# A change to a kernel

A Trainium2 kernel in raw Bass. Each change is traced through the code before it is run; then its result is given, and at the end why.

## The inputs

From the reference program:

~~~python
D_MODEL = 1024
BATCH = 1
SEQ = 512
DEPTH = 1
HEAD_DIM = 64
FOX_HEADS = 8
NSA_HEADS = 8
NSA_KV_HEADS = 2
CMP_BLOCK = 32
CMP_STRIDE = 16
CMP_HIDDEN = 256
SLC_BLOCK = 64
SLC_TOPK = 16
WINDOW = 512
Q_BLOCK = 128
N_GROUPS = 4
EXPERTS_PER_GROUP = 4
N_EXPERTS = N_GROUPS * EXPERTS_PER_GROUP
TOP_K_IN_GROUP = 2
D_EXPERT = 512
RMS_EPS = 1e-6
NEG_INF = -1e30
FORCE_SCORE = 1e4
FOX_W = FOX_HEADS * HEAD_DIM
NSA_W = NSA_HEADS * HEAD_DIM
NSA_KV_W = NSA_KV_HEADS * HEAD_DIM
IN_COLS = (FOX_W, FOX_W, FOX_W, FOX_HEADS,
           NSA_W, NSA_KV_W, NSA_KV_W, NSA_KV_W, NSA_KV_W, NSA_KV_W, NSA_KV_W, 3 * NSA_HEADS,
           D_MODEL, D_MODEL)
D_IN = sum(IN_COLS)
A_HEADS = 8
A_HEAD_DIM = 64
A_WIDTH = A_HEADS * A_HEAD_DIM
DECAY_LORA = 64
ICLR_LORA = 64
DECAY_SCALE = 0.6065306597
GN_EPS = 64e-5
B_HEADS = 8
QK_NOPE_DIM = 64
QK_ROPE_DIM = 32
V_HEAD_DIM = 64
Q_LORA_RANK = 256
KV_LORA_RANK = 128
B_WIDTH = B_HEADS * V_HEAD_DIM
ROPE_THETA = 10000.0
NORM_EPS = 1e-6
def setup_inputs(seed=0):
    out = dict(first_inputs(seed))
    for name, value in second_inputs(seed + 1).items():
        if name != "x":
            out[name + "_2"] = value
    return out
def setup_inputs(seed=0):
    import zlib
    import numpy as np
    out = dict(_drawn_inputs(seed))
    spreads = {}
    factors = {'fox_q_g': 6.794,
     'fox_k_g': 3.632,
     'nsa_q_g': 7.496,
     'nsa_k_g': 5.155,
     'b_router': 8.0,
     'b_gate_2': 23.002,
     'k_k_2': 47.704,
     'gn_bias_2': 57.281,
     'g_q_2': 8.0,
     'g_kv_2': 6.847,
     'w0_2': 3.307,
     'w_decay_up_2': 5.807,
     'w_iclr_up_2': 2.775,
     'k_a_2': 8.0,
     'gn_gain_2': 8.0}
    for name, (base, spread) in spreads.items():
        noise = np.random.default_rng([zlib.crc32(name.encode()), seed]).standard_normal(out[name].shape)
        drawn = base * np.exp(spread * noise) if base else spread * noise
        out[name] = __import__('jax').numpy.asarray(drawn.astype(out[name].dtype))
    for name, factor in factors.items():
        out[name] = (out[name] * factor).astype(out[name].dtype)
    return out
~~~

## The kernel

This version passes the check below. Parts that the changes do not touch are left out, as marked.

~~~python
from contextlib import ExitStack
import numpy as np
import concourse.bass as bass
from concourse import mybir
F32 = mybir.dt.float32
BF16 = mybir.dt.bfloat16
U32 = mybir.dt.uint32
I32 = mybir.dt.int32
ALU = mybir.AluOpType
ACT = mybir.ActivationFunctionType
AX = mybir.AxisListType
EPS = 1e-6
# ... lines 13 to 55 left out
    def wait_ge(self, sem, n):
        if self.seen.get(sem.name, 0) < n:
            self.eng.wait_ge(sem, n)
            self.seen[sem.name] = n
    def after(self):
        if self.n:
            self.eng.wait_ge(self.own, self.n)
    def chain(self, f):
        self.after()
        self.n += 1
        return f().then_inc(self.own, 1)
# ... lines 67 to 72 left out
        self.at = {r: 0 for r in rings}
        self.uses = [0] * len(banks)
        self.table = {}
    def take(self, pe, ring, key):
        b = self.rings[ring][self.at[ring] % len(self.rings[ring])]
        self.at[ring] += 1
        assert key not in self.table, key
        self.uses[b] += 1
        self.table[key] = (b, self.uses[b])
        if self.uses[b] > 1:
            pe.wait_ge(self.sfree[b], self.uses[b] - 1)
        return self.banks[b]
    def ap(self, key):
        return self.banks[self.table[key][0]]
    def full(self, key):
        return self.sfull[self.table[key][0]]
    def free(self, key):
        return self.sfree[self.table[key][0]]
    def filled(self, key):
        b, u = self.table[key]
        return self.sfull[b], u
    def drained(self, key):
        b, u = self.table[key]
        return self.sfree[b], u
# ... lines 97 to 99 left out
        self.table, self.before, self.held, self.ends, self.n = {}, {}, {}, {}, 0
# ... lines 101 to 104 left out
        self.before[name], self.held[s] = self.held.get(s), name
        v = self.slots[s][:, 0:k * cols].rearrange("p (k n) -> p k n", n=cols)
        self.table[name] = (s, v, self.count[s])
    def ap(self, name):
        return self.table[name][1]
    def sem(self, name):
        return self.sems[self.table[name][0]]
# ... lines 112 to 119 left out
        self.sem, self.n = sem, 0
# ... lines 121 to 123 left out
def weave(first, second, take=1, of=1):
# ... lines 125 to 133 left out
    for step in range(len(items) + len(stages) - 1):
        for s, stage in enumerate(stages):
# ... lines 136 to 138 left out
def pipe(items, *stages):
    for _ in steps(items, *stages):
        pass
def after_steps(n, g):
    for _ in range(n):
        yield 1
    yield from g
class Place:
    def __init__(self, t, n, at=0):
        self.t, self.n, self.at = t, n, at
    def take(self, *shape):
        k = int(np.prod(shape))
        assert self.at + k <= self.n, (self.at, k, self.n)
        v = self.t[:, self.at:self.at + k]
        self.at += k
        if len(shape) == 2:
            v = v.rearrange("p (a b) -> p a b", b=shape[1])
        if len(shape) == 3:
            v = v.rearrange("p (a b c) -> p a b c", b=shape[1], c=shape[2])
        return v
def bc(ap, n):
    return ap.unsqueeze(len(ap.shape)).to_broadcast([*ap.shape, n])
def mid(ap, n):
    return ap.unsqueeze(1).to_broadcast([ap.shape[0], n, *ap.shape[1:]])
def flat(ap):
    return ap.rearrange("p a b -> p (a b)")
def wcols(w, c0, n, rows=1024):
    return w[0:rows, c0:c0 + n].rearrange("(k p) n -> p k n", p=128)
def build(nc, a, coff, out, xs_dram, ys_dram):
    with ExitStack() as ctx:
        sem = lambda name: ctx.enter_context(nc.semaphore(name))
        pt, vt, st, gt = nc.tensor, nc.vector, nc.scalar, nc.gpsimd
        pe = Eng(nc.tensor, sem("tensor_own"))
        ve = Eng(nc.vector, sem("vector_own"))
        ac = Eng(nc.scalar, sem("scalar_own"))
        po = Eng(nc.gpsimd, sem("gpsimd_own"))
        sy = Eng(nc.sync, sem("sync_own"))
        ncst = sum(v[1] for v in coff.values())
        sb = lambda name, shape, dt=F32: ctx.enter_context(nc.sbuf_tensor(name, shape, dt))
        cst = sb("cst", [128, ncst])
        C = {k: cst[:, o:o + n] for k, (o, n) in coff.items()}
# ... lines 180 to 183 left out
        X = sb("X", [128, 4, 1024])
        HT = sb("HT", [128, 8, 512])
        NW = 3
# ... lines 187 to 192 stand in the diff
        BR = sb("BR", [128, 28])
        SM = sb("SM", [128, 1024])
        ARN = 29050
        AR = sb("AR", [128, ARN])
        banks = [ctx.enter_context(nc.psum_tensor(f"pb{i}", [128, 512], F32))[:, :] for i in range(8)]
        P = Psum(banks, {"S": (0, 1, 2), "T": (3, 4, 5), "O": (6, 7)},
                 [sem(f"bank{i}_full") for i in range(8)], [sem(f"bank{i}_free") for i in range(8)])
# ... lines 200 to 242 left out
        s_yst = [sem(f"expert_rows{i}_stored") for i in range(2)]
        s_sil = sem("expert_gates_ready")
        s_hz = sem("hidden_rows_cleared")
        s_yz = sem("overflow_rows_cleared")
# ... lines 247 to 251 left out
        s_ctl = sem("overflow_counted")
        s_row = sem("rows_of_picks_ready")
# ... lines 254 to 259 stand in the diff
        s_lats = sem("latents_scaled")
        s_ang = sem("angles_ready")
# ... lines 262 to 293 left out
        s_dia = sem("receptance_sums_ready")
        s_drow = sem("block_decays_ready")
# ... lines 296 to 302 stand in the diff
        s_out = sem("rows_stored")
        s_wt = [sem(f"weights{i}_loaded") for i in range(NW + 6)]
        small = Place(SM, 992)
        small_c = Place(SM, 1024, 992)
        smark = small.at
        ALLT = range(4)
        mm = pt.matmul
# ... lines 310 to 344 left out
        for step in range(17):
# ... lines 346 to 383 left out
        def start_sy():
            def rows_in(t):
                nc.sync.dma_start(X[:, t, :], a["x"][0, t * 128:(t + 1) * 128, :]).then_inc(s_x[t], 16)
# ... lines 387 to 397 left out
        def start_po():
# ... lines 399 to 404 left out
            for name, o, n in (("b_forget", 0, 8), ("b_group", 8, 4), ("b_router", 12, 16)):
                gt.dma_start(BR[:, o:o + n], a[name].to_broadcast([128, n])).then_inc(s_rows, 16)
# ... lines 407 to 431 left out
        class Norm:
            def __init__(self, tag, n, gcol, at, junk_at=None, to=HT):
                scr = Place(AR, ARN, at)
                self.tag, self.n, self.gcol, self.to = tag, n, gcol, to
                self.buf = scr.take(2, 1024)
                if junk_at is not None:
                    scr = Place(AR, ARN, junk_at)
                self.junk = scr.take(1024)
                self.ss, self.rs, self.m, self.y = (scr.take(4) for _ in range(4))
            def scale_ac(self, t):
                c = slice(t, t + 1)
                st.activation(self.junk, X[:, t, :], ACT.Square, accum_out=self.ss[:, c]).then_inc(s_square, 1)
                rstd_ac(self.m[:, c], self.y[:, c])
            def scale_ve(self, t, stored=None):
                c = slice(t, t + 1)
                ve.wait_ge(*square_h.nxt())
                rstd_ve(self.rs[:, c], self.ss[:, c], 1024, self.m[:, c], self.y[:, c])
                if t > 1:
                    ve.wait_ge(*P.filled(("norm", self.tag, t - 2, 1)))
                    if stored is not None:
                        ve.wait_ge(stored, 16 * (t // 2))
                ve.after()
                vt.tensor_scalar(self.buf[:, t % 2, :], X[:, t, :], self.rs[:, c], None, ALU.mult).then_inc(s_xn, 1)
            def turn_pe(self, t):
                pe.wait_ge(s_xn, 4 * self.n + t + 1)
                for g in range(2):
                    s = P.take(pe, "T", ("norm", self.tag, t, g))
                    for j in range(4):
                        k = 4 * g + j
                        r = pt.transpose(s[:, j * 128:(j + 1) * 128], self.buf[:, t % 2, k * 128:(k + 1) * 128], ident)
                    r.then_inc(P.full(("norm", self.tag, t, g)), 1)
            def turn_ve(self, t):
                for g in range(2):
                    key = ("norm", self.tag, t, g)
                    ve.wait_ge(*P.filled(key))
                    vt.tensor_tensor(self.to[:, 4 * g:4 * g + 4, t * 128:(t + 1) * 128],
                                     P.ap(key).rearrange("p (k q) -> p k q", q=128),
                                     bc(PT[:, self.gcol + 4 * g:self.gcol + 4 * g + 4], 128),
                                     ALU.mult).then_inc(P.free(key), 1)
            def turned(self, t, e):
                e.wait_ge(*P.drained(("norm", self.tag, t, 0)))
                e.wait_ge(*P.drained(("norm", self.tag, t, 1)))
# ... lines 474 to 519 left out
        class AttendPairs:
# ... lines 521 to 532 left out
            def steps_pe(self, tag, heads, V, biased=True):
# ... lines 534 to 543 left out
                def turn(x):
# ... lines 545 to 574 left out
            def steps_ve(self, tag, bias, gate, fin):
# ... lines 576 to 588 left out
                def turn(x):
# ... lines 590 to 610 left out
            def steps_ac(self, tag, biased=True):
# ... lines 612 to 629 left out
                def turn(x):
                    L, n = (x["i"] + 1) * 128, x["n"]
                    ac.wait_ge(*P.filled(("t", tag, n, 1)))
                    st.copy(self.pT[n % 2][:, 1, 0:L], P.ap(("t", tag, n, 1))[:, 0:L]).then_inc(
                        P.free(("t", tag, n, 1)), 1)
                def spread(x):
                    i = x["i"]
                    if x["p"] == 3:
# ... lines 638 to 641 left out
                        st.copy(self.R, P.ap(("r", tag, i))).then_inc(P.free(("r", tag, i)), 1)
                yield from steps(pairs2, score, None, turn, None, spread)
        def turn4_pe(key, src, n, ring="T"):
            s = P.take(pe, ring, key)
            for j in range(n):
                r = pt.transpose(s[:, j * 128:(j + 1) * 128], src[:, j * 128:(j + 1) * 128], ident)
            r.then_inc(P.full(key), 1)
# ... lines 649 to 653 left out
        ar = Place(AR, ARN)
# ... lines 655 to 674 left out
        def fox_v_ac(t):
            ac.wait_ge(*P.filled(("fox_v", t)))
            st.copy(fv[:, t, :], P.ap(("fox_v", t))).then_inc(P.free(("fox_v", t)), 1)
# ... lines 678 to 748 left out
        def fox_qk_pe():
# ... lines 750 to 755 left out
            pt.transpose(s[0:32, 0:128], flat(cum), ident).then_inc(P.full("cum_t"), 1)
# ... lines 757 to 783 left out
        def fox_bias_po():
# ... lines 785 to 787 left out
            po.wait_ge(s_cst, 64)
            gt.dma_start(flat(bias), ys_dram[0:4, :].rearrange("a b -> (a b)").unsqueeze(0).to_broadcast(
                [128, 4096])).then_inc(s_fb, 16)
            po.chain(lambda: gt.memset(AR[:, 23040:24064], 0.0))
            po.after()
            gt.dma_start(ys_dram[OROW:2944, :].rearrange("(b p) d -> p b d", p=128),
                         AR[:, 23040:24064].unsqueeze(1).to_broadcast([128, 11, 1024])).then_inc(s_yz, 16)
        att = AttendPairs(scr2, small)
        def fox_pe():
            for t in ALLT:
                for tag in ("fq", "fk"):
                    pe.wait_ge(*P.drained(("turn", tag, t)))
# ... lines 800 to 836 left out
        def nsa_pe():
# ... lines 838 to 841 left out
            def turn(t):
# ... lines 843 to 864 left out
        def nsa_ac():
# ... lines 866 to 876 left out
            def compressed(c):
                ac.wait_ge(*P.filled(("nsa_c", c)))
                st.copy(kvT[:, c, :], P.ap(("nsa_c", c))).then_inc(P.free(("nsa_c", c)), 1)
# ... lines 880 to 892 left out
        def nsa_ve():
            heads_ve("nsa_q", "nq", "fk", -0.125)
            for t in ALLT:
                ht4.norm_ve(kvs[t % 2], None, 1.0, ("turn", "nkv", t - 2) if t > 1 else ("turn", "nq", 2 + t))
        def nsa_po():
            po.wait_ge(s_yz, 16)
            for hp in range(2):
                po.wait_ge(*P.drained(("s", "fox", 15, hp)))
            po.chain(lambda: gt.memset(X2[:, :, 511:512], 0.0))
            gt.memset(vbd, 0.0).then_inc(s_z, 1)
# ... lines 903 to 906 left out
                    gt.tensor_scalar(bias[:, h, t * 128:(t + 1) * 128], C["io"], -sl, -sl * 128 * t, ALU.mult,
                                     ALU.add).then_inc(s_nb, 1)
                po.chain(lambda: gt.tensor_scalar(tmpo[:, 32 * h:32 * h + 32], C["io"][:, 0:32], -16.0 * sl, -31.0 * sl,
                                                  ALU.mult, ALU.add))
            po.after()
            for i in ALLT:
                gt.tensor_tensor(cbias[:, i], tmpo.rearrange("p (h n) -> p h n", n=32),
                                 mid(C["cmask"][:, 32 * i:32 * i + 32], 8), ALU.add).then_inc(s_cb, 1)
# ... lines 915 to 1025 left out
        def cmp_ve():
            for c in range(2):
                for g in range(2):
                    for h in range(2):
# ... lines 1030 to 1032 left out
                        vt.tensor_tensor(win[c][:, 8 * h:8 * h + 8, 31 * g:31 * g + 31], xw,
                                         bc(PT[:, o:o + 8], 31), ALU.add).then_inc(s_win, 1)
# ... lines 1035 to 1055 left out
            for i in ALLT:
# ... lines 1057 to 1070 left out
                vt.tensor_tensor(pv, pv, bc(nm8, 32), ALU.subtract).then_inc(s_cmin, 1)
# ... lines 1072 to 1078 left out
                vt.tensor_tensor(pv, pv, bc(ri8b, 32), ALU.mult).then_inc(s_mx, 1)
                yield 1
                ve.wait_ge(*P.filled(("ct", i)))
                vt.tensor_copy(flat(pcT[i % 2]), P.ap(("ct", i))[:, 0:256]).then_inc(P.free(("ct", i)), 1)
# ... lines 1083 to 1106 left out
        def local_pe():
            for t in ALLT:
                for tag in ("nq", "nkv"):
                    pe.wait_ge(*P.drained(("turn", tag, t)))
# ... lines 1111 to 1122 left out
        class Seven:
# ... lines 1124 to 1214 left out
            def first_ac(self, i, before):
# ... lines 1216 to 1218 left out
                st.copy(self.p1[i], P.ap(self.key("x", i))).then_inc(s_first, 1)
# ... lines 1220 to 1222 left out
        ar = Place(AR, ARN, 3 * 4096)
# ... lines 1224 to 1321 left out
        small.at = smark
        lg = small.take(4, 20)
        lgp = [Place(AR, ARN, 25600).take(256)[:, 128 * i:128 * i + 128] for i in range(2)]
        def ffn_norm_pe():
# ... lines 1326 to 1342 left out
            def logits(t):
                pe.wait_ge(*P.drained(("lgp", t)))
                s = P.take(pe, "S", ("lg", t))
                mm(s[:, 0:20], lgp[t % 2], C["eye32"], start=True, stop=True).then_inc(P.full(("lg", t)), 1)
# ... lines 1347 to 1444 left out
        f4, f1 = small.take(4, 4), small.take(4)
        em = small.take(4, 4, 4)
        ein = small.take(4, 4)
        o1, o2, e2 = small.take(4, 4), small.take(4, 4), small.take(4, 4)
# ... lines 1449 to 1457 stand in the diff
        ctli = small.take(1 + OV).bitcast(I32)
        op_ = Place(AR, ARN, 26456)
        ohp, ohb = op_.take(8, CAP), op_.take(8, 16)
        op_ = Place(AR, ARN, 26456)
        op_.take(8 * CAP + 8 * 16)
        e7 = op_.take(OV, 16)
        PO, PM, q_, F_, BK = (op_.take(4, 16) for _ in range(5))
        CN, nov, ovi, ovb = (op_.take(16) for _ in range(4))
# ... lines 1466 to 1471 stand in the diff
            ve.chain(lambda: vt.tensor_reduce(f1, f4, AX.X, ALU.min))
            ve.chain(lambda: vt.tensor_tensor(dst, mid(e4c, 4), bc(f1, 4), ALU.is_equal))
        def route_ve():
# ... lines 1475 to 1482 left out
            vt.tensor_tensor(g1, gl, bc(m1, 4), ALU.subtract).then_inc(s_rt, 1)
# ... lines 1484 to 1492 left out
            vt.reduce_max(m3, e2, AX.X).then_inc(s_rt, 1)
# ... lines 1494 to 1510 left out
            for j in range(2):
                vt.tensor_tensor(ohp[:, 4 * j:4 * j + 4, :], mid(C["io"][:, 0:CAP], 4), bc(pos[:, j, :], CAP),
                                 ALU.is_equal).then_inc(s_oneh, 1)
# ... lines 1514 to 1516 left out
            vt.tensor_copy(slots[0:CAP, :], P.ap("slots")[0:CAP, 0:16]).then_inc(P.free("slots"), 1)
        def weights_ve():
            ve.wait_ge(s_rta, 2)
            ve.chain(lambda: vt.reduce_sum(pg, gx, AX.X))
            ve.chain(lambda: vt.tensor_scalar(ps_, p2, 1.0, None, ALU.add))
            ve.chain(lambda: vt.tensor_tensor(ps_, ps_, pg, ALU.mult))
            ve.chain(lambda: vt.reciprocal(p1, ps_))
# ... lines 1524 to 1529 stand in the diff
                                                         op1=ALU.add))
            ve.chain(lambda: vt.tensor_tensor_scan(ovi, ones16, nov, 0.0, ALU.mult, ALU.add))
            ve.chain(lambda: vt.tensor_tensor(ovb, ovi, nov, ALU.subtract))
            ve.chain(lambda: vt.tensor_tensor(e7, mid(ovi, OV), C["b10"].rearrange("p (b e) -> p b e", e=16), ALU.is_le))
# ... lines 1534 to 1550 left out
            for j, (R_, M_) in enumerate(((PO, M1), (PO, M2), (BK, M1), (BK, M2))):
                ve.chain(lambda: vt.tensor_tensor(PM, R_, M_, ALU.mult))
                ve.chain(lambda: vt.reduce_sum(pb[:, j, :], PM, AX.X))
            ve.chain(lambda: vt.scalar_tensor_tensor(out=rowf, in0=pb[:, 2:4, :], scalar=float(CAP), in1=pb[:, 0:2, :],
                                                     op0=ALU.mult, op1=ALU.add))
# ... lines 1556 to 1563 stand in the diff
                    i = 4 * j + t
                    ve.chain(lambda: vt.tensor_scalar(ohb2[:, i, :], C["io"][:, 0:OV], pb[:, 2 + j, t:t + 1],
                                                      C["token"][:, t:t + 1], ALU.is_equal, ALU.mult))
            ve.after()
            for j in range(2):
                vt.tensor_tensor(ohp2[:, 4 * j:4 * j + 4, :], mid(C["io"], 4), bc(pb[:, j, :], 128),
                                 ALU.is_equal).then_inc(s_oneh, 1)
# ... lines 1571 to 1576 stand in the diff
            ac.wait_ge(s_rt, 2)
            st.activation(p2, m3, ACT.Exp).then_inc(s_rta, 1)
# ... lines 1579 to 1593 left out
        def places_pe():
            pe.wait_ge(s_oneh, 4)
            s = P.take(pe, "T", "slots_over")
            for i in range(8):
                r = mm(s[:, 0:OV], ohp2[:, i, :], ohb2[:, i, :], start=i == 0, stop=i == 7)
            r.then_inc(P.full("slots_over"), 1)
        ar = Place(AR, ARN, 4 * 4096)
# ... lines 1601 to 1606 stand in the diff
        blocks = range(16)
        op_ = Place(AR, ARN, 26112)
# ... lines 1609 to 1629 left out
                vt.tensor_scalar(r_, r_, -PIF, None, ALU.max).then_inc(s_ang, 1)
        def angles_ac():
# ... lines 1632 to 1637 stand in the diff
                for hf in range(2):
                    s = P.take(pe, "T", ("xt", b, hf))
# ... lines 1640 to 1644 left out
            def first_rows(b):
# ... lines 1646 to 1654 left out
            def hidden_turn(b):
# ... lines 1656 to 1662 left out
            def last_rows(b):
# ... lines 1664 to 1668 left out
                r.then_inc(P.full(("gb", b)), 1)
                for n in ("eg", "eu"):
                    W.last((n, b), ("gb", b))
            def down(b):
# ... lines 1673 to 1680 left out
                r.then_inc(P.full(("ya", b)), 1)
# ... lines 1682 to 1687 left out
                r.then_inc(P.full(("yb", b)), 1)
                W.last(("ed", b), ("yb", b))
            for step in range(18):
                for stage, b in ((turn, step), (first_rows, step - 1), (hidden_turn, step - 2), (last_rows, step - 1),
                                 (down, step - 2)):
                    if 0 <= b < 16:
                        stage(b)
                    if stage is hidden_turn and step == 4:
# ... lines 1696 to 1701 stand in the diff
                    key = ("xt", b, hf)
                    ve.wait_ge(*P.filled(key))
                    if b > 1:
                        ve.wait_ge(*P.filled(("gb", b - 2)))
                    vt.tensor_tensor(XT[b % 2][:, 4 * hf:4 * hf + 4, :],
                                     P.ap(key).rearrange("p (k q) -> p k q", q=128)[:, :, 0:CAP],
                                     bc(PT[:, 8 + 4 * hf:12 + 4 * hf], CAP), ALU.mult).then_inc(P.free(key), 1)
            def first_rows(b):
# ... lines 1710 to 1715 left out
            def last_rows(b):
                ve.wait_ge(s_sil, 2 * b + 2)
                ve.wait_ge(*P.filled(("gb", b)))
                vt.tensor_tensor(hb[b % 2][64:128, 0:256], P.ap(("gb", b))[64:128, 0:256], sil[b % 2][64:128, 0:256],
# ... lines 1720 to 1725 stand in the diff
            for step in range(18):
                for stage, b in ((turn, step), (first_rows, step - 1), (last_rows, step - 1), (down, step - 2)):
                    if 0 <= b < 16:
                        stage(b)
# ... lines 1730 to 1732 left out
                    if stage is turn and step == 5:
                        places_end_ve()
                    if stage is turn and step == 6:
# ... lines 1736 to 1741 stand in the diff
                if b > 1:
                    ac.wait_ge(*P.drained(("ga", b - 2)))
                st.activation(sil[b % 2][0:64, :], P.ap(("ga", b))[64:128, :], ACT.Silu).then_inc(s_sil, 1)
            def hidden_turn(b):
                ac.wait_ge(*P.filled(("ht", b)))
                if b > 1:
                    ac.wait_ge(*P.filled(("yb", b - 2)))
                st.activation(hT[b % 2], P.ap(("ht", b)).rearrange("p (k q) -> p k q", q=128),
                              ACT.Copy).then_inc(P.free(("ht", b)), 1)
            def last_rows(b):
                ac.wait_ge(*P.filled(("gb", b)))
                if b > 1:
                    ac.wait_ge(*P.drained(("gb", b - 2)))
# ... lines 1755 to 1760 stand in the diff
            for step in range(18):
                for stage, b in ((first_rows, step - 1), (hidden_turn, step - 2), (last_rows, step - 1),
                                 (down, step - 2)):
# ... lines 1764 to 1769 left out
        def moe_po():
            def fetch(b):
# ... lines 1772 to 1777 left out
                at = bass.IndirectOffsetOnAxis(ap=slots[0:CAP, b:b + 1], axis=0)
                gt.indirect_dma_start(G[b % 3][0:CAP, :], None, xs_dram, at).then_inc(s_gath[b % 3], 16)
# ... lines 1780 to 1782 left out
            def store(b):
                y, r0 = Y[b % 2], CAP * b
                if b == 5:
                    over_count(po)
                    gt.dma_start(posr, a["positions_2"][0].rearrange("(t p) -> p t", p=128),
                                 allow_slow_non_contiguous=True).then_inc(s_pos, 16)
                po.wait_ge(*P.drained(("ya", b)))
                for c in range(2):
                    gt.dma_start(ys_dram[r0:r0 + 64, 512 * c:512 * c + 512], y[64 * c:64 * c + 64, 0:512]).then_inc(
                        s_yst[b % 2], 16)
                po.wait_ge(*P.drained(("yb", b)))
# ... lines 1794 to 1800 stand in the diff
        ovstep = 9
        def over_sy(ev):
            sy.eng.wait_ge(s_oin, 4)
            for b in range(OV):
# ... lines 1805 to 1811 left out
        def over_po():
            for b in range(OV):
                if b:
                    gt.wait_ge(s_ovf, ovstep * b)
                at = bass.IndirectOffsetOnAxis(ap=oslots[:, b:b + 1], axis=0)
                gt.indirect_dma_start(G0, None, xs_dram, at).then_inc(s_ovg, 16)
# ... lines 1818 to 1823 stand in the diff
                pt.wait_ge(s_ovd, 48 * (b + 1))
                pt.wait_ge(s_ovg, 16 * (b + 1))
# ... lines 1826 to 1846 left out
        def over_ve():
            for b in range(OV):
                n = ovstep * b
                vt.wait_ge(s_ovf, n + 1)
                for hf in range(2):
                    r = vt.tensor_tensor(XT0[:, 4 * hf:4 * hf + 4, :], banks[hf].rearrange("p (k q) -> p k q", q=128),
                                         bc(PT[:, 8 + 4 * hf:12 + 4 * hf], 128), ALU.mult)
# ... lines 1854 to 1859 stand in the diff
                st.wait_ge(s_ovf, n + 3)
                st.activation(sil0, banks[2], ACT.Silu).then_inc(s_ovf, 1)
# ... lines 1862 to 1873 left out
        def over(e, body):
            with e.eng.If(count[e.own.name] > 0):
                e.eng.drain().then_inc(s_oin, 1)
                e.eng.wait_ge(s_oin, 4)
                body()
                e.eng.drain().then_inc(s_oout, 1)
# ... lines 1880 to 1883 left out
        def over_count_sync():
            over_count(sy)
            experts_over.extend(sy.eng.value_load(ctli[0:1, 1 + b:2 + b], min_val=0, max_val=15) for b in range(OV))
        def over_sync():
            with sy.eng.If(count[sy.own.name] > 0):
                over_sy(experts_over)
# ... lines 1890 to 1896 stand in the diff
        oB = ar.take(4, 512)
        base2 = ar.at
# ... lines 1899 to 1905 left out
        oBT = Place(AR, ARN, base2 + 7 * 2048).take(4, 512)
# ... lines 1907 to 1931 stand in the diff
                pe.wait_ge(*W.loaded("latent"))
# ... lines 1933 to 1939 left out
        def latent_norm_ve():
# ... lines 1941 to 1947 stand in the diff
                    ve.wait_ge(*P.filled(("norm", "n3", t - 2, 1)))
                ve.after()
                vt.scalar_tensor_tensor(out=norm3.buf[:, t % 2, :], in0=X[:, t, :], scalar=norm3.rs[:, c], in1=g3,
                                        op0=ALU.mult, op1=ALU.mult).then_inc(s_xn, 1)
# ... lines 1952 to 1958 stand in the diff
                    ac.wait_ge(*P.filled(key))
                    st.activation(HT[:, 4 * g:4 * g + 4, t * 128:(t + 1) * 128],
                                  P.ap(key).rearrange("p (k q) -> p k q", q=128), ACT.Copy).then_inc(P.free(key), 1)
            def latent(t):
                ac.wait_ge(*P.filled(("latent", t)))
                st.copy(cb[:, t, :], P.ap(("latent", t))[:, 0:416]).then_inc(P.free(("latent", t)), 1)
# ... lines 1965 to 1977 left out
        def rope_ve(dst, src, t, nh, u, sem_out=None):
# ... lines 1979 to 1986 left out
            if sem_out is None:
# ... lines 1988 to 1990 left out
        def mla_ve():
# ... lines 1992 to 2007 left out
            for t in ALLT:
                key = ("qpe", t)
                ve.wait_ge(*P.filled(key))
                vt.tensor_scalar(flat(qp[t]), P.ap(key)[:, 0:256], -msc, None, ALU.mult).then_inc(P.free(key), 1)
# ... lines 2012 to 2081 left out
        def mla_ac():
# ... lines 2083 to 2088 left out
            for t in ALLT:
                ac.wait_ge(*P.filled(("mv", t)))
                st.copy(mv[:, t, :], P.ap(("mv", t))).then_inc(P.free(("mv", t)), 1)
# ... lines 2092 to 2131 left out
        ar = Place(AR, ARN, base2)
# ... lines 2133 to 2171 left out
        def feature_ac(n):
            ac.wait_ge(*P.filled(("feat", n)))
            st.copy(feat_to[n], P.ap(("feat", n))).then_inc(P.free(("feat", n)), 1)
# ... lines 2175 to 2187 left out
        class Quarters:
# ... lines 2189 to 2264 left out
            def first_ac(self):
# ... lines 2266 to 2268 left out
                st.copy(p1s, self.view("x")).then_inc(s_first2, 1)
            def c11_ac(self):
                ac.wait_ge(*P.filled(self.key("x")))
                st.copy(self.c11, self.view("x")).then_inc(P.free(self.key("x")), 1)
# ... lines 2273 to 2390 left out
        def block_products_pe():
            pe.wait_ge(s_app, 4)
            s = [P.take(pe, "T", ("L", hp)) for hp in range(2)]
            for t in ALLT:
                for n in range(4):
                    for i in range(4):
                        for hp in range(2):
                            q, c0, h = slice(128 * t + 32 * i, 128 * t + 32 * i + 32), 128 * t + 32 * n, 64 * hp
# ... lines 2399 to 2627 left out
        def chunks_pe(ended):
# ... lines 2629 to 2664 left out
            for t in ALLT:
# ... lines 2666 to 2673 left out
                for n in range(4):
                    for i in range(4):
                        for j, x in enumerate((alT, rT)):
                            for hp in range(2):
                                k0, c0 = 128 * t + 32 * i, 64 * n + 32 * j
# ... lines 2679 to 2809 left out
        def chunks_ac(ended):
# ... lines 2811 to 2823 left out
            for t in ALLT:
# ... lines 2825 to 2836 left out
                st.copy(Bt[:, :, 0:64], v8(P.ap(("al", t)))).then_inc(P.free(("al", t)), 1)
                ac.wait_ge(*P.filled(("akv", t)))
                st.copy(Bt[:, :, 64:128], v8(P.ap(("akv", t)))).then_inc(P.free(("akv", t)), 1)
# ... lines 2840 to 2856 left out
                for i in range(4):
                    b = 4 * t + i
                    if b < 15:
                        ac.wait_ge(*P.filled(("r", b)))
                        st.copy(Rs[b % 5], P.ap(("r", b))[:, 0:256].rearrange("p (n v) -> p n v", v=64)).then_inc(
# ... lines 2862 to 2880 left out
        def group_mean_ve(t):
# ... lines 2882 to 2887 left out
            vt.tensor_tensor(y, y, bc(mu8, 64), ALU.subtract).then_inc(s_yc, 1)
# ... lines 2889 to 2905 left out
        def chunks_ve(ended):
# ... lines 2907 to 2913 left out
            for t in ALLT:
# ... lines 2915 to 2917 left out
                for hp in range(2):
# ... lines 2919 to 2921 left out
                    vt.tensor_tensor(AKRK.rearrange("p (n two) t -> p n two t", two=2)[:, :, hp, :],
                                     P.ap(("akrk", t, hp))[:, 0:256].rearrange("p (n t) -> p n t", t=64),
                                     mid(C["mask32"], 4), ALU.mult).then_inc(P.free(("akrk", t, hp)), 1)
                for hp in range(2):
                    ve.wait_ge(*P.filled(("rb", t, hp)))
                    vt.tensor_tensor(RBt.rearrange("p (n two) t -> p n two t", two=2)[:, :, hp, :],
                                     P.ap(("rb", t, hp)).rearrange("p (n t) -> p n t", t=128),
                                     mid(C["tri32"], 4), ALU.mult).then_inc(P.free(("rb", t, hp)), 1)
# ... lines 2930 to 2966 left out
        def gate_pe(br, c, t):
            pe.wait_ge(*W.loaded(("gate2", c, br)))
            s = P.take(pe, "O", ("g2", br, c, t))
            for k in range(8):
                r = mm(s, HT[:, k, t * 128:(t + 1) * 128], W.ap(("gate2", c, br))[:, k, :], start=k == 0, stop=k == 7)
                if k == 7:
                    r.then_inc(P.full(("g2", br, c, t)), 1)
# ... lines 2974 to 3018 left out
        def gate_ac(br, c, t):
# ... lines 3020 to 3022 left out
            ac.wait_ge(*P.drained(("g2", br, c, t)))
# ... lines 3024 to 3047 left out
        def gate_ve(br, c, t):
# ... lines 3049 to 3052 left out
            ve.wait_ge(*P.filled(("g2", br, c, t)))
            vt.tensor_tensor(sgr[gate_n[(br, c, t)] % 2], P.ap(("g2", br, c, t)), bgr[c],
                             ALU.add).then_inc(P.free(("g2", br, c, t)), 1)
# ... lines 3056 to 3121 left out
        def last_ve():
            for t in ALLT:
# ... lines 3124 to 3138 left out
                vt.tensor_tensor(yo[:, t, :], yo[:, t, :], X[:, t, :], ALU.add).then_inc(s_yo, 1)
        def last_po():
            po.wait_ge(*P.filled(("akrk", 3, 1)))
            po.wait_ge(s_alp, 4)
            gt.dma_start(gpb, a["g_post_2"].unsqueeze(0).to_broadcast([128, 1024])).then_inc(s_fin, 16)
            po.wait_ge(*P.filled(("y", 3, 1)))
            gt.dma_start(X[:, :, :], xv).then_inc(s_fin, 16)
# ... lines 3146 to 3174 left out
        def vector_first():
# ... lines 3176 to 3182 left out
            ve.eng.drain().then_inc(s_loc, 1)
# ... lines 3184 to 3187 left out
        def gpsimd_first():
            start_po()
            fox_bias_po()
            nsa_po()
            merge_left_po()
# ... lines 3193 to 3200 stand in the diff
            nc.sync.dma_start(W.ap(name), src).then_inc(W.sem(name), 16)
        def experts_in(name, b):
            return a[name][0, b].rearrange("(k p) n -> p k n", p=128)
        def sync_first():
# ... lines 3205 to 3211 left out
            for b, up in enumerate(("w_fox_up", "w_nsa_up")):
# ... lines 3213 to 3215 left out
                if b == 0:
                    sy.wait_ge(s_loc, 1)
                    v = W.ap("router")
                    for c0, c1, name in ((0, 4, "w_group"), (4, 20, "w_router"), (20, 32, "w_router")):
                        nc.sync.dma_start(v[:, :, c0:c1], a[name][0].rearrange("(k p) n -> p k n", p=128)[
                            :, :, 0:c1 - c0]).then_inc(W.sem("router"), 16)
# ... lines 3222 to 3252 left out
        def vector_second():
# ... lines 3254 to 3256 left out
            features_ve()
            ended = {}
# ... lines 3259 to 3265 stand in the diff
            last_po()
        def sync_second():
            sy.wait_ge(*P.filled("slots_over"))
            nc.sync.dma_start(g3, a["g_pre_2"].unsqueeze(0).to_broadcast([128, 1024])).then_inc(s_g3, 16)
# ... lines 3270 to 3323 left out
    for key, arr in arrays.items():
# ... lines 3325 to 3331 left out
~~~

## The check

Each version is built for the chip and then run in the instruction-level simulator with its race detector on. The run must end, and the outputs must be finite and agree with the reference within bounds. A version can fail by a data race, a semaphore race, a deadlock, NaN or inf, wrong values, a read of memory that it has not written, or a refusal by the build. The simulator fills memory that was never written with NaN and refuses most reads of bytes that still belong to an earlier tile. The race detector takes semaphore waits and drains, with what follows from them, as order. Queue order serves between TensorE's matmuls and transposes, except in the row-tile case below; on another engine it does not order a compute instruction's write after an earlier compute instruction's read, whatever the distance. It also counts as data races, when nothing orders them, two engines on one PSUM bank and 32-partition quadrant, reads included; two matmuls from different row tiles of one tiling mode into one bank and quadrant; and two Pool instructions in which different Q7 cores both read or both write the same 16 partitions, the cores being counted from each operand's start partition. A wait on an engine's compute instruction covers its earlier compute instructions. Most reads of SBUF or PSUM bytes last written under another tensor's name are refused, padding included.

## Change 1, to the kernel above

~~~diff
--- before.py
+++ after.py
@@ -187,6 +187,8 @@
         CAP, OV = 96, 10
         NBLK = 16 + OV
         OROW = 16 * CAP
+        LATE = 14
+        ZROW = OROW + 128 * OV
         Wt = sb("Wt", [128, NW, 4096])
         PR = sb("PR", [96, 128])
         PT = sb("PT", [128, 96])
@@ -254,6 +256,8 @@
         s_oin = sem("overflow_entered")
         s_oout = sem("overflow_left")
         s_comb = [sem(f"expert_rows_of{t}_gathered") for t in range(4)]
+        s_comb2 = sem("overflow_rows_gathered")
+        s_late = sem("late_picks_ready")
         s_keep = sem("rows_kept")
         s_pos = sem("positions_loaded")
         s_lat = sem("latents_copied")
@@ -296,7 +300,6 @@
         s_pre = sem("decayed_receptances_ready")
         s_yc = sem("centred_rows_ready")
         s_out2 = sem("branch_rows_ready")
-        s_added = sem("expert_rows_added")
         s_mix2 = sem("mixed_rows2_ready")
         s_fin = sem("final_rows_loaded")
         s_yo = sem("final_rows_ready")
@@ -1449,9 +1452,11 @@
         p1, p2, ps_ = small.take(4), small.take(4), small.take(4)
         M1, M2, MM = (small.take(4, 16) for _ in range(3))
         rowf, rowo = small.take(2, 4), small.take(2, 4)
-        rowi = small.take(8).bitcast(U32).rearrange("p (j t) -> p j t", t=4)
         pos = small.take(2, 4)
         pb = small.take(4, 4)
+        rowl = small.take(2, 2, 4)
+        rowli = small.take(16).bitcast(U32).rearrange("p (v j t) -> p v j t", j=2, t=4)
+        lrank, lwt, lwt2 = (small.take(4, 2) for _ in range(3))
         slots = small.take(16).bitcast(U32)
         oslots = small.take(OV).bitcast(U32)
         ctl = small.take(1 + OV)
@@ -1466,6 +1471,8 @@
         ones16 = C["ones"][:, 0:16]
         ohp2 = op_.take(8, 128)
         ohb2 = op_.take(8, OV)
+        lateA, lateB = flat(ohp2)[:, 0:512].rearrange("p (t r) -> p t r", r=128), flat(ohp2)[:, 512:1024].rearrange(
+            "p (t r) -> p t r", r=128)
         def first_least(dst, src):
             ve.chain(lambda: vt.scalar_tensor_tensor(out=f4, in0=src, scalar=0.0, in1=mid(e4c, 4), op0=ALU.is_lt,
                                                      op1=ALU.add))
@@ -1524,6 +1531,10 @@
             ve.chain(lambda: vt.tensor_tensor(p2, p2, p1, ALU.mult))
         def places_ve():
             ve.wait_ge(*P.drained("ranks"))
+            ve.chain(lambda: vt.tensor_copy(lrank, PO[:, :, LATE:16]))
+            ve.chain(lambda: vt.tensor_tensor(lwt, M1[:, :, LATE:16], bc(p1, 2), ALU.mult))
+            ve.chain(lambda: vt.tensor_tensor(lwt2, M2[:, :, LATE:16], bc(p2, 2), ALU.mult))
+            ve.chain(lambda: vt.tensor_tensor(lwt, lwt, lwt2, ALU.add))
             ve.chain(lambda: vt.tensor_scalar(nov, CN, float(CAP), None, ALU.is_gt))
             for c in (CAP + 128.0, CAP + 256.0, CAP + 384.0):
                 ve.chain(lambda: vt.scalar_tensor_tensor(out=nov, in0=CN, scalar=c, in1=nov, op0=ALU.is_gt,
@@ -1556,8 +1567,13 @@
             ve.chain(lambda: vt.tensor_scalar(rowo, pb[:, 2:4, :], 128.0 - CAP, -16 * (128.0 - CAP), ALU.mult, ALU.add))
             ve.chain(lambda: vt.scalar_tensor_tensor(out=rowf, in0=rowo, scalar=0.0, in1=rowf, op0=ALU.max,
                                                      op1=ALU.add))
+            for v, (op, at) in enumerate(((ALU.is_ge, float(CAP * LATE)), (ALU.is_lt, float(OROW)))):
+                ve.chain(lambda: vt.tensor_scalar(rowl[:, v], rowf, at, None, op))
+                ve.chain(lambda: vt.tensor_scalar(rowo, rowf, -1.0, float(ZROW), ALU.mult, ALU.add))
+                ve.chain(lambda: vt.tensor_tensor(rowl[:, v], rowl[:, v], rowo, ALU.mult))
+                ve.chain(lambda: vt.tensor_tensor(rowl[:, v], rowl[:, v], rowf, ALU.add))
             ve.after()
-            vt.tensor_copy(rowi, rowf).then_inc(s_row, 1)
+            vt.tensor_copy(rowli, rowl).then_inc(s_row, 1)
             ve.chain(lambda: vt.tensor_scalar(pb[:, 2:4, :], pb[:, 2:4, :], -16.0, None, ALU.add))
             for j in range(2):
                 for t in ALLT:
@@ -1571,6 +1587,15 @@
         def places_end_ve():
             ve.wait_ge(*P.filled("slots_over"))
             vt.tensor_copy(oslots, P.ap("slots_over")[:, 0:OV]).then_inc(P.free("slots_over"), 1)
+            ve.after()
+            for t in ALLT:
+                for e in range(2):
+                    pick = lrank[:, t, e:e + 1], lwt[:, t, e:e + 1], ALU.is_equal, ALU.mult
+                    vt.tensor_scalar(lateA[:, t, 64 * e:64 * e + 64], C["io"][:, 0:64], *pick)
+                    for c in range(2):
+                        o = 64 * c + 32 * e
+                        r = vt.tensor_scalar(lateB[:, t, o:o + 32], C["io"][:, 64:96], *pick)
+            r.then_inc(s_late, 1)
         def route_ac():
             ac.wait_ge(s_rt, 1)
             st.activation(gx, g1, ACT.Exp).then_inc(s_rta, 1)
@@ -1601,6 +1626,8 @@
         G = [ar.take(1024) for _ in range(3)]
         XT = [ar.take(8, CAP) for _ in range(2)]
         Y = [ar.take(768) for _ in range(2)]
+        late_at = Place(AR, ARN, ar.at - 2 * 768)
+        YA, YB_ = [late_at.take(512) for _ in range(2)], late_at.take(512)
         sil = [ar.take(512) for _ in range(2)]
         hb = [ar.take(512) for _ in range(2)]
         hT = [ar.take(4, 128) for _ in range(2)]
@@ -1632,6 +1659,15 @@
             for i, r_ in enumerate((sinb, cosb)):
                 ac.wait_ge(s_ang, i + 1)
                 st.activation(r_, r_, ACT.Sin).then_inc(s_trig, 1)
+        def late_turn_pe():
+            pe.wait_ge(s_late, 1)
+            turn4_pe("lateA", flat(lateA), 4)
+            turn4_pe("lateB", flat(lateB), 4)
+        def late_turn_ve():
+            for name, x in (("lateA", lateA), ("lateB", lateB)):
+                ve.wait_ge(*P.filled("lateA"))
+                ve.wait_ge(*P.filled("lateB"))
+                vt.tensor_copy(flat(x), P.ap(name)).then_inc(P.free(name), 1)
         def moe_pe():
             def turn(b):
                 pe.wait_ge(s_gath[b % 3], 16 * (b // 3 + 1))
@@ -1696,6 +1732,16 @@
                         places_pe()
                     if stage is hidden_turn and step == 6:
                         over_count(pe)
+                    if stage is hidden_turn and step == 9:
+                        late_turn_pe()
+        g2 = [[AR[:, 4096 + 1024 * (2 * t + j):5120 + 1024 * (2 * t + j)] for j in range(2)] for t in ALLT]
+        def add_two_ve(t):
+            for j, p in enumerate((p1, p2)):
+                ve.chain(lambda: vt.scalar_tensor_tensor(out=X[:, t, :], in0=g2[t][j], scalar=p[:, t:t + 1],
+                                                         in1=X[:, t, :], op0=ALU.mult, op1=ALU.add))
+        def gathered_ve(t):
+            ve.wait_ge(s_comb[t], 32)
+            add_two_ve(t)
         def moe_ve():
             def turn(b):
                 for hf in range(2):
@@ -1720,6 +1766,14 @@
                                  ALU.mult).then_inc(P.free(("gb", b)), 1)
             def down(b):
                 ve.wait_ge(*P.filled(("yb", b)))
+                if b >= LATE:
+                    for i in range(2):
+                        ve.wait_ge(s_yst[i], 32 * 3 * (LATE // 2))
+                    for i in range(4):
+                        o, c0 = 64 * (i // 2) + 32 * (b - LATE), 256 * (i % 2)
+                        r = vt.tensor_copy(YB_[o:o + 32, c0:c0 + 256], P.ap(("yb", b))[32 * i:32 * i + 32, 0:256])
+                    r.then_inc(P.free(("yb", b)), 1)
+                    return
                 if b > 1:
                     ve.wait_ge(s_yst[b % 2], 32 * 3 * (b // 2))
                 vt.tensor_copy(Y[b % 2][:, 512:768], P.ap(("yb", b))[:, 0:256]).then_inc(P.free(("yb", b)), 1)
@@ -1736,6 +1790,14 @@
                         over_count(ve)
                     if stage is turn and step == 8:
                         angles_ve()
+                    if stage is turn and step == 10:
+                        late_turn_ve()
+                    if step == 16 and stage is last_rows:
+                        gathered_ve(0)
+                        gathered_ve(1)
+                    if step == 17 and stage is last_rows:
+                        gathered_ve(2)
+                        gathered_ve(3)
         def moe_ac():
             def first_rows(b):
                 ac.wait_ge(*P.filled(("ga", b)))
@@ -1755,6 +1817,14 @@
                 st.activation(sil[b % 2][64:128, 0:256], P.ap(("gb", b))[0:64, 0:256], ACT.Silu).then_inc(s_sil, 1)
             def down(b):
                 ac.wait_ge(*P.filled(("ya", b)))
+                if b >= LATE:
+                    for i in range(2):
+                        ac.wait_ge(s_yst[i], 32 * 3 * (LATE // 2))
+                    for c in range(2):
+                        o = 64 * (b - LATE)
+                        r = st.copy(YA[c][o:o + 64, :], P.ap(("ya", b))[64 * c:64 * c + 64, :])
+                    r.then_inc(P.free(("ya", b)), 1)
+                    return
                 if b > 1:
                     ac.wait_ge(s_yst[b % 2], 32 * 3 * (b // 2))
                 st.activation(Y[b % 2][:, 0:512], P.ap(("ya", b)), ACT.Copy).then_inc(P.free(("ya", b)), 1)
@@ -1794,7 +1864,18 @@
                 for c in range(4):
                     gt.dma_start(ys_dram[r0 + 64:r0 + 96, 256 * c:256 * c + 256],
                                  y[32 * c:32 * c + 32, 512:768]).then_inc(s_yst[b % 2], 16)
-            pipe(blocks, fetch, None, None, store)
+            pipe(blocks, fetch, None, None, lambda b: store(b) if b < LATE else None)
+            gather_po()
+        def gather_po():
+            po.wait_ge(s_row, 1)
+            for i in range(2):
+                po.wait_ge(s_yst[i], 32 * 3 * (LATE // 2))
+            po.wait_ge(*P.filled(("gb", 14)))
+            po.wait_ge(*P.filled(("yb", 12)))
+            for t in ALLT:
+                for j in range(2):
+                    at = bass.IndirectOffsetOnAxis(ap=rowli[:, 0, j, t:t + 1], axis=0)
+                    gt.indirect_dma_start(g2[t][j], None, ys_dram, at).then_inc(s_comb[t], 16)
         op_ = Place(AR, ARN)
         G0, XT0, Y0, sil0, hb0, hT0 = (op_.take(*n) for n in ((1024,), (8, 128), (1024,), (512,), (512,), (4, 128)))
         ov_g, ov_u, ov_d = (Wt[:, i, :].rearrange("p (k n) -> p k n", n=n) for i, n in ((0, 512), (1, 512), (2, 1024)))
@@ -1818,6 +1899,10 @@
                 gt.wait_ge(s_ovf, ovstep * b + ovstep)
                 gt.dma_start(ys_dram[OROW + b * 128:OROW + (b + 1) * 128, :], Y0).then_inc(s_ovn, 16)
                 gt.wait_ge(s_ovn, 16 * (b + 1))
+            for t in ALLT:
+                for j in range(2):
+                    at = bass.IndirectOffsetOnAxis(ap=rowli[:, 1, j, t:t + 1], axis=0)
+                    gt.indirect_dma_start(g2[t][j], None, ys_dram, at).then_inc(s_comb2, 16)
         def over_pe():
             for b in range(OV):
                 n = ovstep * b
@@ -1854,6 +1939,13 @@
                 r.then_inc(s_ovf, 1)
                 vt.wait_ge(s_ovf, n + 4)
                 vt.tensor_tensor(hb0, banks[3], sil0, ALU.mult).then_inc(s_ovf, 1)
+            vt.wait_ge(s_comb2, 128)
+            for j, p in enumerate((p1, p2)):
+                if j:
+                    vt.drain()
+                for t in ALLT:
+                    vt.scalar_tensor_tensor(out=X[:, t, :], in0=g2[t][j], scalar=p[:, t:t + 1], in1=X[:, t, :],
+                                            op0=ALU.mult, op1=ALU.add)
         def over_ac():
             for b in range(OV):
                 n = ovstep * b
@@ -1890,7 +1982,6 @@
             with sy.eng.Else():
                 sy.eng.sem_inc(s_skip, 1)
         w2 = a["w_in_2"]
-        g2 = [[AR[:, 4096 + 1024 * (2 * t + j):5120 + 1024 * (2 * t + j)] for j in range(2)] for t in ALLT]
         xv = xs_dram.rearrange("(t p) d -> p t d", p=128)
         ar = Place(AR, ARN)
         oA = ar.take(4, 512)
@@ -1907,25 +1998,39 @@
         g3 = Place(AR, ARN, 26456).take(1024)
         szT = Place(AR, ARN, 26624).take(4, 512)
         ss8, mm8, yy8, rr8 = (small_c.take(2, 4) for _ in range(4))
-        norm3 = Norm("n3", 2, 16, 20000)
-        def add_rows_po():
-            po.wait_ge(s_row, 1)
-            for t in ALLT:
-                for j in range(2):
-                    at = bass.IndirectOffsetOnAxis(ap=rowi[:, j, t:t + 1], axis=0)
-                    gt.indirect_dma_start(g2[t][j], None, ys_dram, at).then_inc(s_comb[t], 16)
-            po.wait_ge(s_added, 4)
+        norm3 = Norm("n3", 2, 16, 22528)
+        def keep_rows_po():
+            for t in ALLT:
+                for c in range(2):
+                    po.wait_ge(*P.drained(("late", t, c)))
             gt.dma_start(xv, X[:, :, :]).then_inc(s_keep, 16)
-        def add_rows_ve(t):
-            ve.wait_ge(s_comb[t], 32)
-            ve.chain(lambda: vt.scalar_tensor_tensor(out=X[:, t, :], in0=g2[t][0], scalar=p1[:, t:t + 1],
-                                                     in1=X[:, t, :], op0=ALU.mult, op1=ALU.add))
-            ve.after()
-            vt.scalar_tensor_tensor(out=X[:, t, :], in0=g2[t][1], scalar=p2[:, t:t + 1], in1=X[:, t, :],
-                                    op0=ALU.mult, op1=ALU.add).then_inc(s_added, 1)
-            ve.wait_ge(s_added, t + 1)
+        def late_rows_pe(t):
+            for name in ("lateA", "lateB"):
+                pe.wait_ge(*P.drained(name))
+            for b in (14, 15):
+                pe.wait_ge(*P.drained(("ya", b)))
+            s = [P.take(pe, late_rings[t][c], ("late", t, c)) for c in range(2)]
+            for c in range(2):
+                mm(s[c], lateA[:, t, :], YA[c], start=True, stop=False)
+            for b in (14, 15):
+                pe.wait_ge(*P.drained(("yb", b)))
+            for c in range(2):
+                k = slice(64 * c, 64 * c + 64)
+                mm(s[c], lateB[k, t, :], YB_[k, :], start=False, stop=True).then_inc(P.full(("late", t, c)), 1)
+        late_rings = ("OO", "SS", "ST", "OO")
+        def late_rows_ve(t):
+            for c in range(2):
+                key, x = ("late", t, c), X[:, t, 512 * c:512 * c + 512]
+                ve.wait_ge(*P.filled(key))
+                r = vt.tensor_tensor(x, P.ap(key), x, ALU.add)
+                r.then_inc(P.free(key), 1)
+            for c in range(2):
+                ve.wait_ge(*P.drained(("late", t, c)))
         def latent_norm_pe():
+            for t in range(3):
+                late_rows_pe(t)
             norm3.turn_pe(0)
+            late_rows_pe(3)
             for t in ALLT:
                 key = ("latent", t)
                 norm3.turned(t, pe)
@@ -1941,7 +2046,7 @@
             ve.wait_ge(s_g3, 16)
             for t in ALLT:
                 c = slice(t, t + 1)
-                add_rows_ve(t)
+                late_rows_ve(t)
                 ve.wait_ge(*square_h.nxt())
                 rstd_ve(norm3.rs[:, c], norm3.ss[:, c], 1024, norm3.m[:, c], norm3.y[:, c])
                 if t > 1:
@@ -1952,7 +2057,8 @@
         def latent_norm_ac():
             both_tables()
             def rows(t):
-                ac.wait_ge(s_added, t + 1)
+                for c in range(2):
+                    ac.wait_ge(*P.drained(("late", t, c)))
                 norm3.scale_ac(t)
                 for g in range(2):
                     key = ("norm", "n3", t, g)
@@ -3193,8 +3299,6 @@
             merge_po()
             ffn_norm_po()
             moe_po()
-            for i in range(2):
-                po.wait_ge(s_yst[i], 32 * 3 * 8)
         def load(name, src):
             if W.old(name) is not None:
                 sy.wait_ge(*P.filled(W.old(name)))
@@ -3259,7 +3363,7 @@
             weave(dense_ve(ended), chunks_ve(ended), 4, 5)
             last_ve()
         def gpsimd_second():
-            add_rows_po()
+            keep_rows_po()
             feature_sums_po()
             chunk_start_po()
             chunks_po()
~~~

### Trace

1. The diff, hunk by hunk.
- LATE = 14 and ZROW = 1536 + 1280 = 2816 are added. Semaphores s_comb2 and s_late are added; s_added is removed.
- Small tiles: rowi is replaced by rowl, rowli, lrank, lwt, lwt2.
- lateA and lateB lie over ohp2 in AR.
- places_ve takes ranks and weights of experts 14 and 15, and writes two row tables into rowli.
- places_end_ve builds lateA and lateB and increments s_late.
- YA and YB_ lie over Y. late_turn_pe and late_turn_ve transpose lateA and lateB through PSUM ring "T".
- moe_pe calls late_turn_pe at step 9; moe_ve calls late_turn_ve at step 10 and gathered_ve at steps 16 and 17.
- The down stages on Vector and Scalar keep blocks 14 and 15 on chip. moe_po stores only b < 14, then gathers into g2.
- The overflow branch gathers the second table and adds it.
- norm3 moves to 22528; late_rows_pe and late_rows_ve replace add_rows. Final waits in gpsimd_first go.

2. Row tables. v = 0 sends rowf >= 1344 to 2816; v = 1 sends rowf < 1536 to 2816. `ys_dram[OROW:2944, :]` is zeroed with 11 blocks of 128 rows, and overflow block 9 ends at row 2816. Row 2816 therefore stays zero, and both tables are sound.

3. lateA over ohp2. From 26456: 896, 160, 320 and 64 columns put ohp2 at 27896 to 28920. Can Vector overwrite it while places_pe reads it? places_end_ve starts with `ve.wait_ge(*P.filled("slots_over"))`, raised by the last of the eight matmuls, so the reads are over. lateA columns are 64e..64e+63 and lateB columns 64c + 32e..+31; both cover all 128. The pointer scalars lrank and lwt are both F32. ve.after() orders the chained writes of lrank and lwt, given that places_ve runs before (its call is left out).

4. YA and YB_. G is 16384..19456, XT ..20992, Y ..22528. The late area starts at 22528 - 1536 = 20992 and takes 3 x 512, exactly Y. Stores per block are 2 + 4 = 6 DMAs, 96 counts; seven blocks of each parity give 672 = `32 * 3 * (LATE // 2)`. Both writers wait for both parities at 672, so the old rows have left. norm3 occupies 22528..25616, clear of the late area.

5. Ring "T" in the block loop. The ring is `"T": (3, 4, 5)`, three banks. `take` assigns banks round robin in TensorE program order, and on reuse does `pe.wait_ge(self.sfree[b], self.uses[b] - 1)`, so it needs the previous use of that bank freed.
Users seen: `s = P.take(pe, "T", ("xt", b, hf))`, two per block; "slots_over", one; and now turn4_pe with its default `ring="T"`, two more. Rings of ht, ga, gb, ya, yb stand in lines left out.

6. First the existing extra take. TensorE at step 4 takes slots_over after hidden_turn, then at step 5 takes xt5_0 and xt5_1. With no other T takes between, slots_over holds one bank, and the two xt tiles use the other two. Vector runs turn(5), then places_end_ve frees slots_over. Three tiles fit in three banks, so that order is workable.

7. Now step 9. TensorE order in a step is turn, first_rows, hidden_turn, last_rows, down, with the call under `if stage is hidden_turn and step == 9:`. So the T takes run: xt9_0, xt9_1, (possibly others), lateA, lateB, (possibly others), then at step 10 xt10_0, xt10_1.
Say lateA takes bank a and lateB bank a+1. With nothing between, xt10_0 takes a+2, and xt10_1 takes bank a again. Its wait requires lateA's free.

8. Who frees lateA? Only late_turn_ve: `vt.tensor_copy(flat(x), P.ap(name)).then_inc(P.free(name), 1)`. When is that issued? moe_ve runs `stage(b)` first, and then `if stage is turn and step == 10: late_turn_ve()`. So Vector first completes turn(10), whose loop over hf does `ve.wait_ge(*P.filled(key))` for ("xt", 10, 0) and then ("xt", 10, 1).

9. The cycle by hand. TensorE step 10, hf = 0: takes a+2, transposes, raises full. Vector multiplies and frees it. TensorE hf = 1: take waits on sfree[a] for lateA's free. Vector hf = 1: waits on the full of xt10_1. The copy that frees lateA stands behind that wait in Vector's stream. Neither can advance.

10. Can left-out takes save it? If one T take lies between lateB and xt10_0, it gets a+2, and xt10_0 itself meets bank a. With two or more, an earlier tile meets it, still before turn(10) on TensorE, while Vector's late_turn_ve still follows turn(10). A take before lateA only shifts a. Four T takes from lateA to xt10_1 exceed three banks in every case. Could another free on bank a make up the count? Each use is freed once, and `self.uses[b] - 1` counts lateA itself, so no. Could late_turn_ve be reached earlier through lines 1730 to 1732? They are left out, but its one visible call is the added one under step 10. The wait is in raw Bass program order, so nothing reorders it.

11. Is the point reached? lateA's transposes wait s_late >= 1, raised by places_end_ve at Vector step 5, before. lateA's and lateB's own banks are freed by Vector's earlier turns. So nothing stops sooner in these lines.

12. Remaining places, briefly. The g2 gathers write AR 4096..12288 after gb14 and yb12; which weight slots lie there is left out. In the overflow branch hT0 is 4096..4608, over g2[0][0]; the drain on entry and `gt.wait_ge(s_ovf, ...)` before the second gather order it. s_comb2 reaches 8 x 16 = 128, the count waited for. keep_rows_po waits for all eight late frees.

13. Weighing. The cycle of TensorE waiting for lateA's bank and Vector waiting for xt10 comes at step 10, on every schedule, before the gathers and the late rows are reached. Any fault in the gather waits would lie later and is only possible. The forecast is a deadlock in the expert block loop.

Verdict before the run: it deadlocks (chance of passing: 5 in 100).

### Result

The version deadlocked.

~~~text
DeadlockException: Deadlock detected!
simulate(): machine quiescent with 16 timeline(s) still parked — deadlock:
  Core 0: PE waits for ACT, ACT waits for PE.
  The program has branches, so an instruction said to be still to come may never run.
  Core 0: PE is stuck at I-3017 (Matmult, kernel.py:1678): bank4_free (Sem117) is 64 and must be >= 65. ACT I-4570 (Activation, kernel.py:1811) would add 1, but comes 58 instructions after I-4483, where ACT is stuck; 57 more instructions would add to it.
  Core 0: ACT is stuck at I-4483 (EventSemaphore, just before kernel.py:1806): bank2_full (Sem107) is 62 and must be >= 63. PE I-3038 (Matmult, kernel.py:1689) would add 1, but comes 20 instructions after I-3017, where PE is stuck; 3
~~~

## Trying a fix

Steps 7 to 9 found it. PE's bank4_free shortfall, 64 against 65, is likely lateA's missing Vector free; ACT's I-4570 is merely a later adder. ACT misses bank2_full, 63, behind PE. The text is cut. `late_turn_ve` must precede Vector's turn(10).

~~~diff
--- before.py
+++ after.py
@@ -1791,5 +1791,5 @@
                     if stage is turn and step == 8:
                         angles_ve()
-                    if stage is turn and step == 10:
+                    if stage is down and step == 9:
                         late_turn_ve()
                     if step == 16 and stage is last_rows:
~~~

TensorE transposes lateA and lateB in step 9 before last_rows(8) and down(7), so Vector's copies after down(7) wait for nothing that needs their banks. Both banks are then freed before turn(10). Slots_over already ran one extra take. The risk is a fault hidden so far: the g2 gathers over weight slots, later tiles over lateA, or the rings of the late rows beside the left-out latent takes. Passing is somewhat likelier than not. Chance of passing: 62 in 100.

The patched version passed the check.

The run confirms that freeing both tiles before turn(10) ends the deadlock and that nothing behind it fails the check; it was not run on a chip. The patch cures the fault: the copies and tiles stay, and only their place in Vector's stream moves. It gives up the freedom to make them after turn(10). Moving `late_turn_pe` behind TensorE's turn(10) likely mends it too, untested. The try called lateA's free only the likely missing one. By step 10 the first take to meet a bank still held by the late tiles meets lateA's, however many takes the left-out lines add, and the passing run, which moves only the copies, bears this out.

## Why change 1 failed

The rule is in the code: `take` waits for the bank's previous use to be freed, and raw Bass keeps each engine's program order. A free that stands behind a wait on a tile which needs that bank never comes.

Before the change the only extra take here was "slots_over". It held one bank, so the two xt tiles of the next step had the other two, and Vector could finish turn(5) before freeing it.

A chip would hang too: the Trainium skill's page on debugging hangs names an unsatisfiable set of semaphore waits as a usual cause. Not run.

The trace in hindsight. Steps 7 to 10 decided it, and the passing run bears them out. The message prints a TensorE and ACT pair instead; ACT is likely a bystander held up by the stuck TensorE. The sums recounted hold: 672 store counts, 27896 to 28920 for ohp2, 128 for s_comb2, row 2816. Steps 5, 10 and 12 left hidden takes and weight slots open. Since the line named for ACT is the ht copy and it frees a bank of "T", ht uses that ring too; other unseen keys stay open. Step 12's doubt about the gathers named no fault, and the failing run did not get that far. The patched version keeps those waits as they were and passes the check.

To carry over. When extra tiles enter a shared PSUM ring between pipeline stages, count the takes from the first extra tile until its free, and check that the freeing engine reaches that free before any wait on the tile that needs the bank next, or on TensorE work behind that tile's take.
